# A change to a kernel

A Trainium2 kernel in Tile for eight cores. Each change is traced through the code before it is run; then its result is given, and at the end why.

## The reference

~~~python
import jax, jax.numpy as jnp
from jax import lax
import numpy as np
D_MODEL = 1024
BATCH = 1
SEQ = 2048
DEPTH = 1
CHUNK = 64
MEM_LEN = 256
D_CONV = 3 * D_MODEL // 8
CONV_K = 31
D_POOL = 3 * D_MODEL // 8
POOL_WINDOWS = (2, 4, 8, 16)
N_POOL_GROUPS = len(POOL_WINDOWS)
POOL_GROUP = D_POOL // N_POOL_GROUPS
D_MEM = D_MODEL - D_CONV - D_POOL
N_MEM_HEADS = 4
MEM_HEAD_DIM = D_MEM // N_MEM_HEADS
D_MIX = D_CONV + D_POOL + D_MEM
D_IN = 2 * D_CONV + D_POOL + D_MEM
D_FF = 11 * D_MODEL // 4
FFN_K = 3
LN_EPS = 1e-5
DEEPNORM_ALPHA = (2.0 * DEPTH) ** 0.25
DEEPNORM_BETA = (8.0 * DEPTH) ** -0.25
kernel_name = "hybrid_conv_pool_memxattn_deepnorm_encoder"
def layer_norm(x, g, b):
    xf = x.astype(jnp.float32)
    mu = jnp.mean(xf, axis=-1, keepdims=True)
    var = jnp.mean(jnp.square(xf - mu), axis=-1, keepdims=True)
    return ((xf - mu) * lax.rsqrt(var + LN_EPS) * g.astype(jnp.float32) + b.astype(jnp.float32)).astype(x.dtype)
def causal_depthwise_conv(u, w, b):
    k, c = w.shape
    y = lax.conv_general_dilated(
        u, w[:, None, :].astype(u.dtype), window_strides=(1,), padding=[(k - 1, 0)],
        dimension_numbers=("NWC", "WIO", "NWC"), feature_group_count=c)
    return y + b.astype(u.dtype)
def pool_mixer(u, w_pool, scale):
    s = u.shape[1]
    uf = u.astype(jnp.float32)
    c = jnp.cumsum(uf, axis=1)
    maxw = max(POOL_WINDOWS)
    cp = jnp.pad(c, ((0, 0), (maxw, 0), (0, 0)))
    t1 = jnp.arange(1, s + 1, dtype=jnp.float32)[:, None]
    outs = []
    for g, w in enumerate(POOL_WINDOWS):
        lo, hi = g * POOL_GROUP, (g + 1) * POOL_GROUP
        win_sum = c[:, :, lo:hi] - cp[:, maxw - w:maxw - w + s, lo:hi]
        outs.append(win_sum / jnp.minimum(t1, float(w)) - uf[:, :, lo:hi])
    d = jnp.stack(outs, axis=2).astype(u.dtype)
    y = jnp.einsum("bsgc,gcd->bsgd", d, w_pool).reshape(u.shape)
    return y * scale
def memory_cross_attention(q, mem, w_mk, w_mv):
    b, s, _ = q.shape
    m = mem.shape[1]
    qh = q.reshape(b, s, N_MEM_HEADS, MEM_HEAD_DIM)
    kh = (mem @ w_mk).reshape(b, m, N_MEM_HEADS, MEM_HEAD_DIM)
    vh = (mem @ w_mv).reshape(b, m, N_MEM_HEADS, MEM_HEAD_DIM)
    scores = jnp.einsum("bshd,bmhd->bhsm", qh, kh).astype(jnp.float32) * (MEM_HEAD_DIM ** -0.5)
    probs = jax.nn.softmax(scores, axis=-1).astype(vh.dtype)
    o = jnp.einsum("bhsm,bmhd->bshd", probs, vh)
    return o.reshape(b, s, D_MEM)
def mixer(x, mem, w_in, conv_w, conv_b, conv_ln_g, conv_ln_b, pool_w, pool_scale, w_mk, w_mv, w_out):
    h = x @ w_in
    a_val = h[..., :D_CONV]
    a_gate = h[..., D_CONV:2 * D_CONV]
    p_in = h[..., 2 * D_CONV:2 * D_CONV + D_POOL]
    q = h[..., 2 * D_CONV + D_POOL:]
    a = a_val * jax.nn.sigmoid(a_gate)
    a = causal_depthwise_conv(a, conv_w, conv_b)
    a = jax.nn.silu(layer_norm(a, conv_ln_g, conv_ln_b))
    p = pool_mixer(p_in, pool_w, pool_scale)
    mo = memory_cross_attention(q, mem, w_mk, w_mv)
    return jnp.concatenate([a, p, mo], axis=-1) @ w_out
def conv_ffn(x, w_up, ffn_conv_w, ffn_conv_b, w_down):
    u = causal_depthwise_conv(x @ w_up, ffn_conv_w, ffn_conv_b)
    g = u[..., :D_FF]
    v = u[..., D_FF:]
    return (jax.nn.silu(g) * v) @ w_down
def setup_float32(seed: int = 0) -> dict:
    key = jax.random.key(0)
    ks = jax.random.split(key, 24)
    f32 = jnp.float32
    nrm = lambda k, shape, s: jax.random.normal(k, shape, f32) * s
    L = DEPTH
    return {
        "x": nrm(ks[0], (BATCH, SEQ, D_MODEL), 1.0),
        "mem": nrm(ks[1], (BATCH, MEM_LEN, D_MODEL), 1.0),
        "ln0_g": 1.0 + nrm(ks[2], (D_MODEL,), 0.02),
        "ln0_b": nrm(ks[3], (D_MODEL,), 0.02),
        "w_in": nrm(ks[4], (L, D_MODEL, D_IN), D_MODEL ** -0.5),
        "conv_w": nrm(ks[5], (L, CONV_K, D_CONV), CONV_K ** -0.5),
        "conv_b": nrm(ks[6], (L, D_CONV), 0.02),
        "conv_ln_g": 1.0 + nrm(ks[7], (L, D_CONV), 0.02),
        "conv_ln_b": nrm(ks[8], (L, D_CONV), 0.02),
        "pool_w": nrm(ks[9], (L, N_POOL_GROUPS, POOL_GROUP, POOL_GROUP), POOL_GROUP ** -0.5),
        "pool_scale": 1.0 + nrm(ks[10], (L, D_POOL), 0.1),
        "w_mk": nrm(ks[11], (L, D_MODEL, D_MEM), D_MODEL ** -0.5),
        "w_mv": nrm(ks[12], (L, D_MODEL, D_MEM), D_MODEL ** -0.5 * DEEPNORM_BETA),
        "w_out": nrm(ks[13], (L, D_MIX, D_MODEL), D_MIX ** -0.5 * DEEPNORM_BETA),
        "ln1_g": 1.0 + nrm(ks[14], (L, D_MODEL), 0.02),
        "ln1_b": nrm(ks[15], (L, D_MODEL), 0.02),
        "w_up": nrm(ks[16], (L, D_MODEL, 2 * D_FF), D_MODEL ** -0.5),
        "ffn_conv_w": nrm(ks[17], (L, FFN_K, 2 * D_FF), FFN_K ** -0.5),
        "ffn_conv_b": nrm(ks[18], (L, 2 * D_FF), 0.02),
        "w_down": nrm(ks[19], (L, D_FF, D_MODEL), D_FF ** -0.5 * DEEPNORM_BETA),
        "ln2_g": 1.0 + nrm(ks[20], (L, D_MODEL), 0.02),
        "ln2_b": nrm(ks[21], (L, D_MODEL), 0.02),
    }
def reference_float32(x, mem, ln0_g, ln0_b, w_in, conv_w, conv_b, conv_ln_g, conv_ln_b, pool_w, pool_scale,
              w_mk, w_mv, w_out, ln1_g, ln1_b, w_up, ffn_conv_w, ffn_conv_b, w_down, ln2_g, ln2_b):
    x = layer_norm(x, ln0_g, ln0_b)
    for l in range(DEPTH):
        y = mixer(x, mem, w_in[l], conv_w[l], conv_b[l], conv_ln_g[l], conv_ln_b[l],
                  pool_w[l], pool_scale[l], w_mk[l], w_mv[l], w_out[l])
        x = layer_norm(DEEPNORM_ALPHA * x + y, ln1_g[l], ln1_b[l])
        y = conv_ffn(x, w_up[l], ffn_conv_w[l], ffn_conv_b[l], w_down[l])
        x = layer_norm(DEEPNORM_ALPHA * x + y, ln2_g[l], ln2_b[l])
    return x
_drawn_inputs = setup_float32
def setup_float32(seed=0):
    import zlib
    import numpy as np
    out = dict(_drawn_inputs(seed))
    spreads = {}
    factors = {'mem': 3.846,
     'ln0_g': 2.669,
     'ln0_b': 2.992,
     'conv_b': 7.414,
     'conv_ln_g': 40.429,
     'conv_ln_b': 44.094,
     'w_mk': 4.455,
     'w_mv': 3.731,
     'ln1_g': 2.757,
     'ln1_b': 2.748,
     'ffn_conv_b': 6.926,
     'ln2_g': 8.744,
     'ln2_b': 8.128}
    for name, (base, spread) in spreads.items():
        noise = np.random.default_rng([zlib.crc32(name.encode()), seed]).standard_normal(out[name].shape)
        drawn = base * np.exp(spread * noise) if base else spread * noise
        out[name] = __import__('jax').numpy.asarray(drawn.astype(out[name].dtype))
    for name, factor in factors.items():
        out[name] = (out[name] * factor).astype(out[name].dtype)
    return out
def setup_inputs():
    return {k: jnp.asarray(v).astype(jnp.bfloat16) for k, v in setup_float32(0).items()}
def reference(**inputs):
    out = reference_float32(**{k: v.astype(jnp.float32) for k, v in inputs.items()})
    return jax.tree.map(lambda v: v.astype(jnp.bfloat16), out)
~~~

## The kernel

This version passes the check below. Parts that the changes do not touch are left out, as marked.

~~~python
from contextlib import ExitStack
import ml_dtypes
import numpy as np
from concourse import bass, mybir
from concourse.libnrt import (
    PhysicalAddress,
    get_dma_mask_from_physical,
    logical_to_physical_core_id,
)
A = mybir.AluOpType
F = mybir.ActivationFunctionType
E = mybir.EngineType
BF = mybir.dt.bfloat16
F32 = mybir.dt.float32
AX = mybir.AxisListType
ALPHA = 2.0 ** 0.25
EPS = 1e-5
WINDOWS = (2, 4, 8, 16)
KC = 31
T = 256
HALO = 32
NW = T + HALO
# ... lines 23 to 25 left out
def _pool_tables():
# ... lines 27 to 29 left out
    for g, w in enumerate(WINDOWS):
# ... lines 31 to 45 left out
def _peer(arm, rank):
    logical = arm.logical - arm.logical % 8 + rank
    return logical_to_physical_core_id(logical, arm.node_id_4, trn_type="TRN2")
def _mask(src, dst):
    return get_dma_mask_from_physical(src, dst)
def _send(tcc, arm, rank, dst, src, sem):
    me, to = int(arm) % 128, _peer(arm, rank)
    pa = PhysicalAddress.from_phys(to)
    tcc.remote_dma(
        dst,
        src,
        remote_sem=sem,
        pid=pa.pnc,
        routing_id=pa.rid,
        dma_engine_mask=_mask(me, to),
    )
def _arrivals(arm, ranks):
    me = int(arm) % 128
    return sum(bin(_mask(_peer(arm, r), me)).count("1") for r in ranks)
def kernel(tc, ins, outs):
# ... lines 66 to 73 left out
    t_i4 = nc.inline_tensor(np.tile(np.eye(32), (4, 1)).astype(bf16), name="t_i4")
    pm = np.concatenate([np.tile(np.eye(128 // g), (g, g)) / g for g in (2, 4)], axis=1)
    t_pm = nc.inline_tensor(pm.astype(np.float32), name="t_pm")
    hm = np.ones((8, 128), np.float32)
    hm[0] = 0
    t_hm = nc.inline_tensor(hm, name="t_hm")
    ctx = ExitStack()
    cp = ctx.enter_context(tc.sbuf_pool(name="const", bufs=1))
    ev = ctx.enter_context(tc.sbuf_pool(name="work", bufs=2))
    ps = ctx.enter_context(tc.psum_pool(name="ps", bufs=8))
    pid = nc.sync.partition_id()
    def ct(shape, dt, name):
        return cp.tile(shape, dt, name=name)
    early = ExitStack()
    ep = early.enter_context(tc.sbuf_pool(name="early", bufs=1))
    def et(shape, dt, name):
        return ep.tile(shape, dt, name=name)
    x = ins["x"][0]
    xt = [et([128, 1024], BF, f"xt{i}") for i in range(2)]
    xh = et([32, 1024], BF, "xh")
    ident = ct([128, 128], BF, "ident")
    mem_t = [et([128, 1024], BF, f"mem{i}") for i in range(2)]
    wk = et([128, 8, 256], BF, "wk")
    wv = et([128, 8, 256], BF, "wv")
# ... lines 98 to 104 stand in the diff
    wo = ins["w_out"][0].rearrange("(k p) n -> k p n", p=128)
    tb0 = et([128, 4, 256], BF, "tb0")
    tb1 = et([128, 4, 128], BF, "tb1")
    tbh = et([128, 4, 256], BF, "tbh")
# ... lines 109 to 165 stand in the diff
    def load_up(b):
        t = ev.tile([128, 8, 2, 256], BF, name="wup", bufs=6)
        for h in range(2):
            nc.sync.dma_start(out=t[:, :, h, :], in_=wup_src[:, :, h, 256 * b : 256 * (b + 1)])
        wup.append(t)
    def load_down(a, b):
        nc.sync.dma_start(out=wd[:, a:b], in_=wd_src[:, a:b])
    def bank(shape=(128, 1024)):
        return ps.tile(list(shape), BF, name="pt", tag="b")
    def mmbank(shape=(128, 512)):
        return ps.tile(list(shape), F32, name="mm", tag="b")
    def finish_stats(mv, n, eps):
        nc.vector.tensor_scalar(out=mv[:n, 2:3], in0=mv[:n, 1:2], scalar1=eps, scalar2=None, op0=A.add)
        nc.gpsimd.tensor_tensor(out=mv[:n, 3:4], in0=mv[:n, 2:3], in1=half[:n], op=A.pow)
    def stats(chunks, n=128, eps=EPS):
        st = ev.tile([128, 2, 6], F32, name="st", bufs=4)
        mv = ev.tile([128, 6], F32, name="mv", bufs=4)
        for i, c in enumerate(chunks):
            nc.vector.bn_stats(out=st[:n, i], in_=c)
        nc.vector.bn_aggr(out=mv[:n, 0:2], in_=st[:n, 0 : len(chunks)])
        finish_stats(mv, n, eps)
        return mv[:n, 0:1], mv[:n, 3:4], mv
    def minus_mu_rs(mv, n=128):
        nc.vector.scalar_tensor_tensor(out=mv[:n, 4:5], in0=mv[:n, 0:1], scalar=-1.0, in1=mv[:n, 3:4], op0=A.mult, op1=A.mult)
        return mv[:n, 4:5]
# ... lines 191 to 223 stand in the diff
        for k in range(8):
            nc.tensor.transpose(p_[:, 128 * k : 128 * k + 128], mem_t[i][:, 128 * k : 128 * k + 128], ident[:])
        nc.scalar.activation(
            out=memT[:, :, 128 * i : 128 * i + 128], in_=p_[:].rearrange("p (k t) -> p k t", k=8), func=F.Copy
        )
    kT = et([128, 2, 256], BF, "kT")
    vv = et([128, 2, 256], BF, "vv")
    p_ = mmbank()
    for c in range(2):
        for k in range(8):
            nc.tensor.matmul(p_[:, 256 * c : 256 * c + 256], wk[:, k, 128 * c : 128 * c + 128], memT[:, k, :],
                             start=(k == 0), stop=(k == 7))
    nc.scalar.activation(out=kT[:].rearrange("p a b -> p (a b)"), in_=p_[:], func=F.Copy)
    for kk in range(0, 8, 2):
        p_ = bank()
        for k in (kk, kk + 1):
            o = 512 * (k - kk)
            for i in range(2):
                nc.tensor.transpose(p_[:, o + 32 + 128 * i : o + 160 + 128 * i],
                                    xn[i][:, 128 * k : 128 * k + 128], ident[:])
            nc.tensor.transpose(p_[:, o : o + 32], xhn[:, 128 * k : 128 * k + 128], ident[0:32, 0:32])
        for k in (kk, kk + 1):
            o = 512 * (k - kk)
            g_, b_ = gb("ln0", k)
            if kk % 4:
# ... lines 249 to 273 stand in the diff
    nc.vector.tensor_scalar(
        out=wT[:], in0=p_[:, 0:96].rearrange("p (q k) -> p q k", k=32)[:, :, 0:KC],
        scalar1=0.5, scalar2=None, op0=A.mult,
    )
    nc.gpsimd.tensor_tensor(
        out=Wd[:],
        in0=i4[:].unsqueeze(1).to_broadcast([128, 3 * KC, 32]),
# ... lines 281 to 301 stand in the diff
        for k in range(8):
# ... lines 303 to 321 stand in the diff
        for c in range(2):
            for hh in range(2):
                nc.tensor.matmul(S[hh][:, 256 * c : 256 * c + 256],
                                 qT[64 * hh : 64 * hh + 64, c, 128 * t : 128 * t + 128],
                                 kT[64 * hh : 64 * hh + 64, c, :], start=True, stop=True)
        sm = ev.tile([128, 4, 4], F32, name="sm")
        for hh in range(2):
            nc.vector.tensor_reduce(out=sm[:, 0, 2 * hh : 2 * hh + 2], in_=S[hh][:].rearrange("p (c m) -> p c m", c=2),
                                    axis=AX.X, op=A.max)
            nc.vector.tensor_scalar(out=sm[:, 1, 2 * hh : 2 * hh + 2], in0=sm[:, 0, 2 * hh : 2 * hh + 2], scalar1=-0.125,
                                    scalar2=None, op0=A.mult)
            for c in range(2):
                j = 2 * hh + c
                nc.scalar.activation(out=P[t][:, j, :], in_=S[hh][:, 256 * c : 256 * c + 256], func=F.Exp,
                                     scale=0.125, bias=sm[:, 1, j : j + 1], accum_out=sm[:, 2, j : j + 1])
        nc.vector.reciprocal(out=sm[:, 3, :], in_=sm[:, 2, :])
        for j in range(4):
            nc.vector.tensor_scalar(out=P[t][:, j, :], in0=P[t][:, j, :], scalar1=sm[:, 3, j : j + 1],
# ... lines 340 to 359 stand in the diff
        for q in range(3):
            nc.tensor.transpose(p_[:, 128 * q : 128 * q + 128], yT[:, q, 128 * t : 128 * t + 128], ident[:])
        mu, rs, _ = stats([p_[:, 0:384]])
# ... lines 363 to 376 stand in the diff
        for j in range(4):
            for m in range(2):
                o = 128 * (2 * j + m)
                nc.tensor.transpose(p_[:, o : o + 128], P[t][:, j, 128 * m : 128 * m + 128], ident[:])
        if t:
# ... lines 382 to 393 stand in the diff
            for hh in range(2):
                j = 2 * hh + c
                nc.tensor.matmul(p_[64 * hh : 64 * hh + 64, 256 * c : 256 * c + 256],
# ... lines 397 to 412 stand in the diff
    nc.vector.tensor_copy(out=fv[:].rearrange("p v c -> p (v c)"), in_=p_[:, 0:176])
    nc.vector.tensor_scalar(out=fv[:, :, 22:44], in0=fv[:, :, 22:44], scalar1=1.0 / ALPHA, scalar2=None, op0=A.mult)
    EPS1 = EPS / ALPHA**2
    x1T = ct([128, 8, 256], BF, "x1T")
    xn1 = [ct([128, 1024], BF, f"xn1{i}") for i in range(2)]
    zb = {}
    def out_mm(t, n, ks, start, stop):
        if start:
            zb[t, n] = mmbank()
        p_ = zb[t, n]
        for j, k in enumerate(ks):
            nc.tensor.matmul(p_[:], mixT[:, k, 128 * t : 128 * t + 128], w_out[:, k, 512 * n : 512 * n + 512],
                             start=(start and j == 0), stop=(stop and k == ks[-1]))
            if start and j == 0:
                for i in range(4):
# ... lines 428 to 441 stand in the diff
                k = 4 * n + i
                nc.tensor.transpose(p_[:, 128 * i : 128 * i + 128], xn1[t][:, 128 * k : 128 * k + 128], ident[:])
            for i in range(4):
                k = 4 * n + i
                g_, b_ = gb("ln1", k)
                dst, src = x1T[:, k, 128 * t : 128 * t + 128], p_[:, 128 * i : 128 * i + 128]
                if n == 0:
# ... lines 449 to 457 stand in the diff
    wd = lp.tile([128, 22, 1024], BF, name="wd")
    load_down(0, 6)
    u01 = ct([128, 2, 22, 2], F32, "u01")
    ulast = ct([128, 88], BF, "ulast")
    uprev = ct([128, 88], BF, "uprev")
    nc.vector.memset(uprev[:], 0.0)
    ul4 = ulast[:].rearrange("p (h i t) -> p h i t", h=2, t=2)
    NP = 6
    banks = {}
    def up_mm(i, lo, hi):
        if i not in banks:
            banks[i] = mmbank()
        w = wup[i // 2]
        for h in range(2):
            for k in (0, 4, 1, 5, 2, 6, 3, 7):
                nc.tensor.matmul(banks[i][:, 256 * h + lo : 256 * h + hi],
                                 w[:, k, h, 128 * (i % 2) : 128 * (i % 2) + 128], x1T[:, k, lo:hi],
                                 start=(k == 0), stop=(k == 7))
    def up_post(i):
        u = banks.pop(i)[:].rearrange("p (h t) -> p h t", h=2)
        nc.vector.tensor_copy(out=u01[:, :, i, :], in_=u[:, :, 0:2])
        nc.vector.tensor_copy(out=ul4[:, :, i, :], in_=u[:, :, 254:256])
        acc = []
        for h in range(2):
            c = 22 * h + i
            a = ev.tile([128, 256], F32, name=f"acc{h}", bufs=2)
            nc.scalar.activation(out=a[:], in_=u[:, h, :], func=F.Identity, scale=fv[:, 2, c : c + 1], bias=fv[:, 3, c : c + 1])
            nc.vector.scalar_tensor_tensor(out=a[:, 1:256], in0=u[:, h, 0:255], scalar=fv[:, 1, c : c + 1],
                                           in1=a[:, 1:256], op0=A.mult, op1=A.add)
            r = ev.tile([128, 256], BF, name=f"accb{h}", bufs=3)
            nc.vector.scalar_tensor_tensor(out=r[:, 2:256], in0=u[:, h, 0:254], scalar=fv[:, 0, c : c + 1],
                                           in1=a[:, 2:256], op0=A.mult, op1=A.add)
            acc.append(r)
        sg = ev.tile([128, 256], BF, name="sg", bufs=3)
# ... lines 492 to 497 stand in the diff
            load_up(6)
            load_up(7)
            load_down(6, 12)
        if i == 6:
            load_up(8)
            load_up(9)
            load_up(10)
            load_down(12, 22)
        if i < NP:
            up_mm(i, 128, 256)
        else:
            up_mm(i, 0, 256)
        up_post(i)
    with tc.collective(replica_groups=GROUPS, shared_outs=[uprev[:]], sems=1) as tcc:
        for arm in tc.SwitchCoreId([E.Pool]):
            r = arm.logical % 8
            if r < 7:
                _send(tcc, arm, r + 1, uprev[:], ulast[:], tcc.sems[0])
            else:
                tcc.wait_entry_barrier(synchronizes=[uprev[:]])
            if r > 0:
                tcc.wait_inc(tcc.sems[0], _arrivals(arm, [r - 1]), acquire=[uprev[:]])
    V = ct([128, 44, 4], F32, "V")
    fix = ct([128, 44, 2], F32, "fix")
    tmp = ct([128, 44, 2], F32, "tmp")
    nc.vector.tensor_copy(out=V[:, :, 2:4], in_=u01[:].rearrange("p h i t -> p (h i) t"))
    nc.vector.tensor_copy(out=V[:, :, 0:2], in_=uprev[:].rearrange("p (c t) -> p c t", t=2))
    def fvb(v):
        return fv[:, v, :].unsqueeze(2).to_broadcast([128, 44, 2])
    nc.vector.tensor_tensor(out=fix[:], in0=V[:, :, 0:2], in1=fvb(0), op=A.mult)
    nc.vector.tensor_tensor(out=tmp[:], in0=V[:, :, 1:3], in1=fvb(1), op=A.mult)
    nc.vector.tensor_tensor(out=fix[:], in0=fix[:], in1=tmp[:], op=A.add)
    nc.vector.tensor_tensor(out=tmp[:], in0=V[:, :, 2:4], in1=fvb(2), op=A.mult)
    nc.vector.tensor_tensor(out=fix[:], in0=fix[:], in1=tmp[:], op=A.add)
    nc.vector.tensor_tensor(out=fix[:], in0=fix[:], in1=fvb(3), op=A.add)
# ... lines 533 to 591 stand in the diff
                    if i == 0:
                        tcc.wait_entry_barrier(synchronizes=[every[i][:]])
# ... lines 594 to 602 stand in the diff
~~~

## The check

Each version is built for the chip and then run in the instruction-level simulator with its race detector on. The run must end, and the outputs must be finite and agree with the reference within bounds. A version can fail by a data race, a semaphore race, a deadlock, NaN or inf, wrong values, a read of memory that it has not written, or a refusal by the build. The simulator fills memory that was never written with NaN and refuses most reads of bytes that still belong to an earlier tile. Tile gives a tile its slot at its first write; tiles of one tag take their slots in the order in which the code first writes them, while other ready work may be reordered; a deadlock over slots is found when the kernel is built.

## Change 1, to the kernel above

~~~diff
--- before.py
+++ after.py
@@ -98,7 +98,8 @@
     w_in = et([128, 8, 1408], BF, "w_in")
     wi = ins["w_in"][0].rearrange("(k p) n -> p k n", p=128)
     hmask = ct([128, 1], F32, "hmask")
-    vec = et([48, 128], BF, "vec")
+    vecA = et([16, 128], BF, "vecA")
+    vecB = et([28, 128], BF, "vecB")
     cw = et([32, 384], BF, "cw")
     i4 = et([128, 32], BF, "i4")
     w_out = et([128, 8, 1024], BF, "w_out")
@@ -109,57 +110,53 @@
     wp = et([96, 6, 128], BF, "wp")
     fvec = et([44, 4, 128], BF, "fvec")
     pmat = ct([128, 256], F32, "pmat")
+    def small(eng, dst, nm):
+        src = ins[nm][:] if nm.startswith("ln0") else ins[nm][0]
+        eng.dma_start(out=dst, in_=src.rearrange("(r f) -> r f", f=128))
+    wiv = lambda a, b, lo, hi: nc.sync.dma_start(out=w_in[:, a:b, lo:hi], in_=wi[:, a:b, lo:hi])
+    vrow = {"ln0_g": 0, "ln0_b": 8, "ln1_g": 0, "ln1_b": 8, "conv_b": 16, "conv_ln_g": 19, "conv_ln_b": 22, "pool_scale": 25}
     nc.scalar.dma_start(out=ident[:], in_=t_id[:, :])
     nc.scalar.dma_start(out=mem_t[0][:], in_=ins["mem"][0, 0:128, :])
     for i in range(2):
         nc.sync.dma_start(out=xt[i][:], in_=x[bass.ds(pid * 256 + 128 * i, 128), :])
     nc.sync.dma_start(out=xh[:], in_=x[bass.ds((pid * 256 + 2016) % 2048, 32), :])
+    for nm in ("ln0_g", "ln0_b"):
+        small(nc.scalar, vecA[vrow[nm] : vrow[nm] + 8, :], nm)
     nc.sync.dma_start(out=mem_t[1][:], in_=ins["mem"][0, 128:256, :])
     nc.sync.dma_start(out=wk[:], in_=ins["w_mk"][0].rearrange("(k p) n -> p k n", p=128))
+    nc.scalar.dma_start(out=cw[:KC, :], in_=ins["conv_w"][0])
+    nc.sync.dma_start(out=i4[:], in_=t_i4[:, :])
     for k in range(0, 8, 2):
-        nc.sync.dma_start(out=w_in[:, k : k + 2, 0:768], in_=wi[:, k : k + 2, 0:768])
+        wiv(k, k + 2, 0, 768)
+    for nm, n in (("conv_b", 3), ("conv_ln_g", 3), ("conv_ln_b", 3), ("pool_scale", 3), ("ln1_g", 8), ("ln1_b", 8)):
+        small(nc.sync, vecB[vrow[nm] : vrow[nm] + n, :], nm)
+    nc.sync.dma_start(out=hmask[:], in_=t_hm[bass.ds(pid, 1), :].rearrange("o p -> p o"))
+    wiv(0, 8, 1152, 1408)
     nc.sync.dma_start(out=wv[:], in_=ins["w_mv"][0].rearrange("(k p) n -> p k n", p=128))
-    nc.sync.dma_start(out=w_in[:, :, 1152:1408], in_=wi[:, :, 1152:1408])
-    nc.sync.dma_start(out=w_in[:, :, 768:1152], in_=wi[:, :, 768:1152])
-    nc.sync.dma_start(out=hmask[:], in_=t_hm[bass.ds(pid, 1), :].rearrange("o p -> p o"))
+    wiv(0, 8, 768, 1152)
     nc.sync.dma_start(
         out=tb0[:].rearrange("p g t -> p (g t)"),
         in_=t_b0[bass.ds((pid + 7) // 8 * 128, 128), :],
     )
     nc.sync.dma_start(out=tb1[:].rearrange("p g t -> p (g t)"), in_=t_b1[:, :])
     nc.sync.dma_start(out=tbh[:].rearrange("p g t -> p (g t)"), in_=t_bh[:, :])
+    nc.vector.memset(wp[:], 0.0)
+    pw = ins["pool_w"][0]
+    for slot, g, lo, n, at in (
+        (0, 0, 0, 96, 0), (1, 1, 0, 32, 96), (2, 1, 32, 64, 0),
+        (3, 2, 0, 64, 64), (4, 2, 64, 32, 0), (5, 3, 0, 96, 32),
+    ):
+        nc.sync.dma_start(out=wp[:, slot, at : at + n], in_=pw[g, :, lo : lo + n])
     nc.sync.dma_start(out=w_out[:, 3:8], in_=wo[3:8].rearrange("k p n -> p k n"))
     nc.sync.dma_start(out=w_out[:, 0], in_=wo[0])
     nc.sync.dma_start(out=w_out[32:128, 1], in_=wo[1][0:96])
     nc.sync.dma_start(out=w_out[0:32, 1], in_=wo[1][96:128])
     nc.sync.dma_start(out=w_out[64:128, 2], in_=wo[2][0:64])
     nc.sync.dma_start(out=w_out[0:64, 2], in_=wo[2][64:128])
-    row = 0
-    vrow = {}
-    for nm, n in (
-        ("ln0_g", 8), ("ln0_b", 8), ("ln1_g", 8), ("ln1_b", 8),
-        ("conv_b", 3), ("conv_ln_g", 3), ("conv_ln_b", 3), ("pool_scale", 3),
-    ):
-        src = ins[nm][:] if nm.startswith("ln0") else ins[nm][0]
-        nc.gpsimd.dma_start(out=vec[row : row + n, :], in_=src.rearrange("(r f) -> r f", f=128))
-        vrow[nm] = row
-        row += n
-    nc.gpsimd.dma_start(out=cw[:KC, :], in_=ins["conv_w"][0])
-    nc.gpsimd.dma_start(out=i4[:], in_=t_i4[:, :])
+    nc.sync.dma_start(out=fvec[:, 0:3, :], in_=ins["ffn_conv_w"][0].rearrange("k (c f) -> c k f", f=128))
+    nc.sync.dma_start(out=fvec[:, 3, :], in_=ins["ffn_conv_b"][0].rearrange("(c f) -> c f", f=128))
     half = ct([128, 1], F32, "half")
     nc.vector.memset(half[:], -0.5)
-    nc.vector.memset(wp[:], 0.0)
-    rows = {}
-    for nm in ("ln1_g", "ln1_b", "ln2_g", "ln2_b"):
-        rows[nm] = ct([128, 1024], BF, "row_" + nm)
-        nc.sync.dma_start(out=rows[nm][:], in_=ins[nm][0].partition_broadcast(128))
-    rowp = {}
-    for nm in ("ln2_g", "ln2_b"):
-        for G in (2, 4):
-            w, n = 1024 // G, 128 // G
-            rowp[nm, G] = ct([128, w], BF, f"row_{nm}_{G}")
-            for q in range(G):
-                nc.vector.tensor_copy(out=rowp[nm, G][n * q : n * q + n, :], in_=rows[nm][n * q : n * q + n, w * q : w * q + w])
     wup_src = ins["w_up"][0].rearrange("(k p) (h n) -> p k h n", p=128, h=2)
     wd_src = ins["w_down"][0].rearrange("(k p) n -> p k n", p=128)
     wup = []
@@ -191,33 +188,31 @@
     def normalize(dst, src, mu, rs):
         nc.vector.tensor_scalar(out=dst, in0=src, scalar1=mu, scalar2=rs, op0=A.subtract, op1=A.mult)
     def gb(nm, k):
-        return (v_t[:, vrow[nm + "_g"] + k : vrow[nm + "_g"] + k + 1], v_t[:, vrow[nm + "_b"] + k : vrow[nm + "_b"] + k + 1])
-    v_t = ct([128, 48], F32, "v_t")
+        v = v_a if nm == "ln0" else v_t
+        return (v[:, vrow[nm + "_g"] + k : vrow[nm + "_g"] + k + 1], v[:, vrow[nm + "_b"] + k : vrow[nm + "_b"] + k + 1])
+    v_a = ct([128, 16], F32, "v_a")
+    v_t = ct([128, 28], F32, "v_t")
     vr = ct([128, 3, 3], F32, "vr")
     wT = ct([128, 3, KC], BF, "wT")
     Wd = et([128, 3 * KC, 32], BF, "Wd")
     fv = ct([128, 4, 44], F32, "fv")
+    region = ctx.enter_context(ExitStack())
+    region.enter_context(tc.manual_schedule(engines={E.PE, E.Pool}))
     warm = bank()
-    for _ in range(24):
+    for _ in range(40):
         nc.tensor.transpose(warm[:, 0:128], ident[:], ident[:])
     xn = [et([128, 1024], BF, f"xn{i}") for i in range(2)]
     xhn = et([32, 1024], BF, "xhn")
     x0T = et([128, 8, NW], BF, "x0T")
-    sq = et([32, 1024], BF, "sq")
-    hs = et([32, 8], F32, "hs")
-    for i in range(2):
-        mu, rs, _ = stats([xt[i][:, 0:512], xt[i][:, 512:1024]])
-        if i == 0:
-            nc.scalar.activation(out=sq[:], in_=xh[:], func=F.Copy, accum_out=hs[:, 0:1])
-            nc.scalar.activation(out=hs[:, 1:2], in_=hs[:, 0:1], func=F.Copy, scale=-1.0 / 1024)
-            nc.scalar.activation(out=sq[:], in_=xh[:], func=F.Square, bias=hs[:, 1:2], accum_out=hs[:, 2:3])
-        normalize(xn[i][:], xt[i][:], mu, rs)
-    nc.vector.tensor_scalar(out=hs[:, 3:4], in0=hs[:, 2:3], scalar1=1.0 / 1024, scalar2=EPS, op0=A.mult, op1=A.add)
-    nc.gpsimd.tensor_tensor(out=hs[:, 4:5], in0=hs[:, 3:4], in1=half[:32], op=A.pow)
-    nc.vector.tensor_scalar(out=xhn[:], in0=xh[:], scalar1=hs[:, 1:2], scalar2=hs[:, 4:5], op0=A.add, op1=A.mult)
+    lay = [(xt[0], xn[0], 128), (xt[1], xn[1], 128), (xh, xhn, 32)]
+    st0 = []
+    for src, dst, n in lay:
+        st0.append(stats([src[:n, 0:512], src[:n, 512:1024]], n))
+    for (src, dst, n), (mu, rs, _) in zip(lay, st0):
+        normalize(dst[:n, :], src[:n, :], mu, rs)
     p_ = bank()
-    nc.tensor.transpose(p_[:, 0:44], vec[0:44, :], ident[0:44, 0:44])
-    nc.vector.tensor_copy(out=v_t[:, 0:44], in_=p_[:, 0:44])
+    nc.tensor.transpose(p_[:, 0:16], vecA[:], ident[0:16, 0:16])
+    nc.vector.tensor_copy(out=v_a[:], in_=p_[:, 0:16])
     memT = et([128, 8, 256], BF, "memT")
     for i in range(2):
         p_ = bank()
@@ -249,25 +244,6 @@
                 nc.vector.tensor_scalar(out=x0T[:, k, :], in0=p_[:, o : o + NW], scalar1=g_, scalar2=b_, op0=A.mult, op1=A.add)
             else:
                 nc.scalar.activation(out=x0T[:, k, :], in_=p_[:, o : o + NW], func=F.Identity, scale=g_, bias=b_)
-    a2T = et([128, 3, NW], BF, "a2T")
-    gl = [mmbank() for _ in range(6)]
-    for n, k in enumerate((0, 2, 1, 3, 4, 6, 5, 7)):
-        for c in (3, 0, 4, 1, 5, 2):
-            nc.tensor.matmul(gl[c][:, :NW], w_in[:, k, 128 * c : 128 * c + 128], x0T[:, k, :], start=(n == 0), stop=(n == 7))
-    for q in range(3):
-        tg = ev.tile([128, NW], BF, name="tg")
-        nc.scalar.activation(out=tg[:], in_=gl[3 + q][:, :NW], func=F.Tanh, scale=0.5)
-        nc.vector.scalar_tensor_tensor(out=a2T[:, q, :], in0=tg[:], scalar=1.0, in1=gl[q][:, :NW], op0=A.add, op1=A.mult)
-    nc.vector.tensor_scalar(out=a2T[:, :, 0:HALO], in0=a2T[:, :, 0:HALO], scalar1=hmask[:, 0:1], scalar2=None, op0=A.mult)
-    cb = vrow["conv_b"]
-    for q in range(3):
-        for j in range(4):
-            i = (j - q) % 4
-            nc.vector.tensor_copy(
-                out=vr[32 * j : 32 * j + 32, :, q],
-                in_=v_t[32 * i : 32 * i + 32, cb : cb + 9].rearrange("p (v q) -> p v q", q=3)[:, :, q],
-            )
-    nc.vector.tensor_scalar(out=v_t[:, 41:44], in0=v_t[:, 41:44], scalar1=1.0 / ALPHA, scalar2=None, op0=A.mult)
     p_ = bank()
     for q in range(3):
         nc.tensor.transpose(p_[:, 32 * q : 32 * q + KC], cw[0:KC, 128 * q : 128 * q + 128], ident[0:KC, 0:KC])
@@ -281,21 +257,16 @@
         in1=wT[:].rearrange("p q k -> p (q k)").unsqueeze(2).to_broadcast([128, 3 * KC, 32]),
         op=A.mult,
     )
-    pw = ins["pool_w"][0]
-    for slot, g, lo, n, at in (
-        (0, 0, 0, 96, 0), (1, 1, 0, 32, 96), (2, 1, 32, 64, 0),
-        (3, 2, 0, 64, 64), (4, 2, 64, 32, 0), (5, 3, 0, 96, 32),
-    ):
-        nc.gpsimd.dma_start(out=wp[:, slot, at : at + n], in_=pw[g, :, lo : lo + n])
-    nc.gpsimd.dma_start(out=fvec[:, 0:3, :], in_=ins["ffn_conv_w"][0].rearrange("k (c f) -> c k f", f=128))
-    nc.gpsimd.dma_start(out=fvec[:, 3, :], in_=ins["ffn_conv_b"][0].rearrange("(c f) -> c f", f=128))
-    nc.gpsimd.dma_start(out=pmat[:], in_=t_pm[:, :])
-    p_ = mmbank()
-    for c in range(2):
-        for k in range(8):
-            nc.tensor.matmul(p_[:, 256 * c : 256 * c + 256], memT[:, k, 128 * c : 128 * c + 128], wv[:, k, :],
-                             start=(k == 0), stop=(k == 7))
-    nc.scalar.activation(out=vv[:].rearrange("p a b -> p (a b)"), in_=p_[:], func=F.Copy)
+    a2T = et([128, 3, NW], BF, "a2T")
+    gl = [mmbank() for _ in range(6)]
+    for n, k in enumerate((0, 2, 1, 3, 4, 6, 5, 7)):
+        for c in (3, 0, 4, 1, 5, 2):
+            nc.tensor.matmul(gl[c][:, :NW], w_in[:, k, 128 * c : 128 * c + 128], x0T[:, k, :], start=(n == 0), stop=(n == 7))
+    for q in range(3):
+        tg = ev.tile([128, NW], BF, name="tg")
+        nc.scalar.activation(out=tg[:], in_=gl[3 + q][:, :NW], func=F.Tanh, scale=0.5)
+        nc.vector.scalar_tensor_tensor(out=a2T[:, q, :], in0=tg[:], scalar=1.0, in1=gl[q][:, :NW], op0=A.add, op1=A.mult)
+    nc.vector.tensor_scalar(out=a2T[:, :, 0:HALO], in0=a2T[:, :, 0:HALO], scalar1=hmask[:, 0:1], scalar2=None, op0=A.mult)
     qT = et([128, 2, 256], BF, "qT")
     p_ = mmbank()
     for c in range(2):
@@ -303,19 +274,25 @@
             nc.tensor.matmul(p_[:, 256 * c : 256 * c + 256], w_in[:, k, 1152 + 128 * c : 1280 + 128 * c],
                              x0T[:, k, HALO:], start=(k == 0), stop=(k == 7))
     nc.scalar.activation(out=qT[:].rearrange("p a b -> p (a b)"), in_=p_[:], func=F.Copy)
-    mixT = et([128, 8, 256], BF, "mixT")
-    cbk = [mmbank() for _ in range(3)]
-    for k in range(KC):
-        for i in range(4):
-            for q in range(3):
-                j = (i + q) % 4
-                nc.tensor.matmul(cbk[q][32 * j : 32 * j + 32, 0:256],
-                                 Wd[32 * i : 32 * i + 32, q * KC + k, :],
-                                 a2T[32 * i : 32 * i + 32, q, 2 + k : 2 + k + 256],
-                                 start=(k == 0), stop=(k == KC - 1), tile_position=(32 * i, 32 * j))
-    yT = et([128, 3, 256], BF, "yT")
+    p_ = mmbank()
+    for c in range(2):
+        for k in range(8):
+            nc.tensor.matmul(p_[:, 256 * c : 256 * c + 256], memT[:, k, 128 * c : 128 * c + 128], wv[:, k, :],
+                             start=(k == 0), stop=(k == 7))
+    nc.scalar.activation(out=vv[:].rearrange("p a b -> p (a b)"), in_=p_[:], func=F.Copy)
+    p_ = bank()
+    nc.tensor.transpose(p_[:, 0:28], vecB[:], ident[0:28, 0:28])
+    nc.vector.tensor_copy(out=v_t[:], in_=p_[:, 0:28])
+    cb = vrow["conv_b"]
     for q in range(3):
-        nc.scalar.activation(out=yT[:, q, :], in_=cbk[q][:, 0:256], func=F.Identity, bias=vr[:, 0, q : q + 1])
+        for j in range(4):
+            i = (j - q) % 4
+            nc.vector.tensor_copy(
+                out=vr[32 * j : 32 * j + 32, :, q],
+                in_=v_t[32 * i : 32 * i + 32, cb : cb + 9].rearrange("p (v q) -> p v q", q=3)[:, :, q],
+            )
+    ps_ = vrow["pool_scale"]
+    nc.vector.tensor_scalar(out=v_t[:, ps_ : ps_ + 3], in0=v_t[:, ps_ : ps_ + 3], scalar1=1.0 / ALPHA, scalar2=None, op0=A.mult)
     P = [et([128, 4, 256], BF, f"P{t}") for t in range(2)]
     for t in range(2):
         S = [mmbank() for _ in range(2)]
@@ -340,20 +317,28 @@
                                     scalar2=1.0 / ALPHA, op0=A.mult, op1=A.mult)
     dummy = et([1, 2], F32, "dummy")
     nc.scalar.activation(out=dummy[:, 0:1], in_=sm[0:1, 2, 3:4], func=F.Silu)
+    mixT = et([128, 8, 256], BF, "mixT")
+    cbk = [mmbank() for _ in range(3)]
+    for k in range(KC):
+        for i in range(4):
+            for q in range(3):
+                j = (i + q) % 4
+                nc.tensor.matmul(cbk[q][32 * j : 32 * j + 32, 0:256],
+                                 Wd[32 * i : 32 * i + 32, q * KC + k, :],
+                                 a2T[32 * i : 32 * i + 32, q, 2 + k : 2 + k + 256],
+                                 start=(k == 0), stop=(k == KC - 1), tile_position=(32 * i, 32 * j))
+    yT = et([128, 3, 256], BF, "yT")
+    for q in range(3):
+        nc.scalar.activation(out=yT[:, q, :], in_=cbk[q][:, 0:256], func=F.Identity, bias=vr[:, 0, q : q + 1])
     pp = [et([128, 384], BF, f"pp{t}") for t in range(2)]
     ph = et([128, 96], BF, "ph")
-    for t in range(2):
+    def pool_in(t):
         p_ = mmbank()
         for k in range(8):
             nc.tensor.matmul(p_[:, 0:384], x0T[:, k, HALO + 128 * t : HALO + 128 * t + 128], w_in[:, k, 768:1152],
                              start=(k == 0), stop=(k == 7))
         nc.scalar.activation(out=pp[t][:], in_=p_[:, 0:384], func=F.Copy)
-    p_ = mmbank()
-    for k in range(8):
-        for g in range(4):
-            nc.tensor.matmul(p_[32 * g : 32 * g + 32, 0:96], x0T[:, k, 0:HALO], w_in[:, k, 768 + 96 * g : 864 + 96 * g],
-                             start=(k == 0), stop=(k == 7), tile_position=(0, 32 * g))
-    nc.vector.tensor_scalar(out=ph[:], in0=p_[:, 0:96], scalar1=hmask[:, 0:1], scalar2=None, op0=A.mult)
+    pool_in(0)
     yn = []
     for t in range(2):
         p_ = bank()
@@ -363,14 +348,13 @@
         y_ = ev.tile([128, 384], BF, name="yn")
         normalize(y_[:], p_[:, 0:384], mu, rs)
         yn.append(y_)
-    dT = et([96, 4, 256], BF, "dT")
-    for g in range(4):
-        p_ = mmbank()
-        nc.tensor.matmul(p_[0:96, 0:256], pp[0][:, 96 * g : 96 * g + 96], tb0[:, g, :], start=True, stop=False)
-        nc.tensor.matmul(p_[0:96, 128:256], pp[1][:, 96 * g : 96 * g + 96], tb1[:, g, :], start=False, stop=False,
-                         skip_group_check=True)
-        nc.tensor.matmul(p_[0:96, 0:256], ph[:], tbh[:, g, :], start=False, stop=True)
-        nc.vector.tensor_copy(out=dT[:, g, :], in_=p_[0:96, 0:256])
+    pool_in(1)
+    p_ = mmbank()
+    for k in range(8):
+        for g in range(4):
+            nc.tensor.matmul(p_[32 * g : 32 * g + 32, 0:96], x0T[:, k, 0:HALO], w_in[:, k, 768 + 96 * g : 864 + 96 * g],
+                             start=(k == 0), stop=(k == 7), tile_position=(0, 32 * g))
+    nc.vector.tensor_scalar(out=ph[:], in0=p_[:, 0:96], scalar1=hmask[:, 0:1], scalar2=None, op0=A.mult)
     PT = et([128, 8, 256], BF, "PT")
     for t in range(2):
         p_ = bank()
@@ -382,12 +366,22 @@
             nc.vector.tensor_copy(out=PT[:, :, 128 * t : 128 * t + 128], in_=p_[:].rearrange("p (j t) -> p j t", j=8))
         else:
             nc.scalar.activation(out=PT[:, :, 128 * t : 128 * t + 128], in_=p_[:].rearrange("p (j t) -> p j t", j=8), func=F.Copy)
-    for c, parts in enumerate((((0, 0), (1, 1)), ((2, 1), (3, 2)), ((4, 2), (5, 3)))):
+    dT = et([96, 4, 256], BF, "dT")
+    for g in range(4):
         p_ = mmbank()
-        for n, (slot, g) in enumerate(parts):
-            nc.tensor.matmul(p_[:, 0:256], wp[:, slot, :], dT[:, g, :], start=(n == 0), stop=(n == 1))
-        nc.scalar.activation(out=mixT[:, 3 + c, :], in_=p_[:, 0:256], func=F.Copy,
-                             scale=v_t[:, vrow["pool_scale"] + c : vrow["pool_scale"] + c + 1])
+        nc.tensor.matmul(p_[0:96, 0:256], pp[0][:, 96 * g : 96 * g + 96], tb0[:, g, :], start=True, stop=False)
+        nc.tensor.matmul(p_[0:96, 128:256], pp[1][:, 96 * g : 96 * g + 96], tb1[:, g, :], start=False, stop=False,
+                         skip_group_check=True)
+        nc.tensor.matmul(p_[0:96, 0:256], ph[:], tbh[:, g, :], start=False, stop=True)
+        nc.vector.tensor_copy(out=dT[:, g, :], in_=p_[0:96, 0:256])
+    for t in range(2):
+        p2 = bank()
+        for q in range(3):
+            nc.tensor.transpose(p2[:, 128 * q : 128 * q + 128], yn[t][:, 128 * q : 128 * q + 128], ident[:])
+        for q in range(3):
+            nc.scalar.activation(out=mixT[:, q, 128 * t : 128 * t + 128], in_=p2[:, 128 * q : 128 * q + 128], func=F.Silu,
+                                 scale=vr[:, 1, q : q + 1], bias=vr[:, 2, q : q + 1])
+    nc.gpsimd.tensor_scalar(out=w_out[:, 0:3], in0=w_out[:, 0:3], scalar1=1.0 / ALPHA, scalar2=None, op0=A.mult)
     p_ = mmbank()
     for c in range(2):
         for m in range(2):
@@ -397,16 +391,22 @@
                                  vv[:, m, 128 * c + 64 * hh : 128 * c + 64 * hh + 64], PT[:, 2 * j + m, :],
                                  start=(m == 0), stop=(m == 1))
     nc.vector.tensor_copy(out=mixT[:, 6:8, :].rearrange("p a b -> p (a b)"), in_=p_[:])
-    for t in range(2):
-        p2 = bank()
-        for q in range(3):
-            nc.tensor.transpose(p2[:, 128 * q : 128 * q + 128], yn[t][:, 128 * q : 128 * q + 128], ident[:])
-        for q in range(3):
-            nc.scalar.activation(out=mixT[:, q, 128 * t : 128 * t + 128], in_=p2[:, 128 * q : 128 * q + 128], func=F.Silu,
-                                 scale=vr[:, 1, q : q + 1], bias=vr[:, 2, q : q + 1])
-    nc.gpsimd.tensor_scalar(out=w_out[:, 0:3], in0=w_out[:, 0:3], scalar1=1.0 / ALPHA, scalar2=None, op0=A.mult)
+    for c, parts in enumerate((((0, 0), (1, 1)), ((2, 1), (3, 2)), ((4, 2), (5, 3)))):
+        p_ = mmbank()
+        for n, (slot, g) in enumerate(parts):
+            nc.tensor.matmul(p_[:, 0:256], wp[:, slot, :], dT[:, g, :], start=(n == 0), stop=(n == 1))
+        nc.scalar.activation(out=mixT[:, 3 + c, :], in_=p_[:, 0:256], func=F.Copy,
+                             scale=v_t[:, vrow["pool_scale"] + c : vrow["pool_scale"] + c + 1])
     for b in range(6):
         load_up(b)
+    nc.sync.dma_start(out=pmat[:], in_=t_pm[:, :])
+    rows = {}
+    for nm in ("ln2_g", "ln2_b"):
+        for G in (2, 4):
+            w, n = 1024 // G, 128 // G
+            rows[nm, G] = ct([128, w], BF, f"row_{nm}_{G}")
+            for q in range(G):
+                nc.sync.dma_start(out=rows[nm, G][n * q : n * q + n, :], in_=ins[nm][0][w * q : w * q + w].partition_broadcast(n))
     p_ = bank()
     for v in range(4):
         nc.tensor.transpose(p_[:, 44 * v : 44 * v + 44], fvec[:, v, :], ident[0:44, 0:44])
@@ -428,14 +428,13 @@
                     nc.tensor.matmul(p_[:, 128 * i : 128 * i + 128],
                                      x0T[:, 4 * n + i, HALO + 128 * t : HALO + 128 * t + 128], ident[:],
                                      start=False, stop=False, skip_group_check=True)
-    for t in range(2):
-        for n in range(2):
-            out_mm(t, n, (3, 4, 5, 6, 7, 0, 1, 2), True, True)
+    def ln1(t):
         z = [zb[t, n] for n in range(2)]
         mu, rs, mv = stats([z[0][:], z[1][:]], eps=EPS1)
         nmr = minus_mu_rs(mv)
         normalize(xn1[t][:, 0:512], z[0][:], mu, rs)
         nc.scalar.activation(out=xn1[t][:, 512:1024], in_=z[1][:], func=F.Identity, scale=rs, bias=nmr)
+    def ln1_T(t):
         for n in range(2):
             p_ = bank()
             for i in range(4):
@@ -449,9 +448,16 @@
                     nc.vector.tensor_scalar(out=dst, in0=src, scalar1=g_, scalar2=b_, op0=A.mult, op1=A.add)
                 else:
                     nc.scalar.activation(out=dst, in_=src, func=F.Identity, scale=g_, bias=b_)
-    x1 = xn1[1]
-    nc.gpsimd.tensor_tensor(out=x1[:], in0=x1[:], in1=rows["ln1_g"][:], op=A.mult)
-    nc.gpsimd.tensor_tensor(out=x1[:], in0=x1[:], in1=rows["ln1_b"][:], op=A.add)
+    order = (3, 4, 5, 6, 7, 0, 1, 2)
+    for n in range(2):
+        out_mm(0, n, order, True, True)
+    ln1(0)
+    out_mm(1, 0, order, True, True)
+    out_mm(1, 1, order[:5], True, False)
+    ln1_T(0)
+    out_mm(1, 1, order[5:], False, True)
+    ln1(1)
+    region.close()
     early.close()
     lp = ctx.enter_context(tc.sbuf_pool(name="late", bufs=1, reuse_waits="tile"))
     hT = lp.tile([128, 22, 256], BF, name="hT")
@@ -492,6 +498,8 @@
         nc.scalar.activation(out=sg[:, 2:256], in_=acc[0][:, 2:256], func=F.Silu)
         nc.gpsimd.tensor_tensor(out=hT[:, i, 2:256], in0=sg[:, 2:256], in1=acc[1][:, 2:256], op=A.mult)
     for i in range(NP):
+        if i == 3:
+            ln1_T(1)
         up_mm(i, 0, 128)
     for i in range(22):
         if i == 2:
@@ -533,59 +541,35 @@
     sgx = ct([128, 22, 2], F32, "sgx")
     nc.scalar.activation(out=sgx[:], in_=fix[:, 0:22, :], func=F.Silu)
     nc.vector.tensor_tensor(out=hT[:, :, 0:2], in0=sgx[:], in1=fix[:, 22:44, :], op=A.mult)
-    PIECES = ((128, 1), (64, 2), (32, 4), (0, 4))
+    PIECES = ((192, 2), (128, 2), (64, 2), (32, 4), (0, 4))
     every = [lp.tile([128, 8, 1024 // G], BF, name=f"every{i}") for i, (_, G) in enumerate(PIECES)]
-    ot = [lp.tile([128, 1024 // G], BF, name=f"ot{i}") for i, (_, G) in enumerate(PIECES)]
     ov = out[0].rearrange("(r t) d -> t r d", r=8)
-    def down(i):
-        t0, G = PIECES[i]
-        n, w = 128 // G, 1024 // G
-        if G == 1:
-            z = lp.tile([128, 1024], F32, name="z")
-            zz = [z[:, 512 * c : 512 * c + 512] for c in range(2)]
-            for c in range(2):
-                p_ = mmbank()
-                for k in range(22):
-                    nc.tensor.matmul(p_[:], hT[:, k, t0 : t0 + 128], wd[:, k, 512 * c : 512 * c + 512],
-                                     start=(k == 0), stop=(k == 21))
-                nc.vector.tensor_tensor(out=zz[c], in0=x1[:, 512 * c : 512 * c + 512], in1=p_[:], op=A.add)
-            mu, rs, _ = stats(zz, eps=EPS1)
-            zz = [z[:]]
-            gr, br = rows["ln2_g"], rows["ln2_b"]
-        else:
-            p_ = mmbank()
-            for k in range(22):
-                for c in range(G):
-                    nc.tensor.matmul(p_[n * c : n * c + n, 0:w], hT[:, k, t0 : t0 + n], wd[:, k, w * c : w * c + w],
-                                     start=(k == 0), stop=(k == 21), tile_position=(0, n * c))
-                if k == 0:
-                    for m in range(w // 128):
-                        for c in range(G):
-                            nc.tensor.matmul(p_[n * c : n * c + n, 128 * m : 128 * m + 128],
-                                             x1T[:, c * w // 128 + m, t0 : t0 + n], ident[:], start=False, stop=False,
-                                             tile_position=(0, n * c), skip_group_check=True)
-            st = ev.tile([128, 6], F32, name="st2")
-            mv = ev.tile([128, 8], F32, name="mv2")
-            nc.vector.bn_stats(out=st[:], in_=p_[:, 0:w])
-            nc.vector.bn_aggr(out=mv[:, 0:2], in_=st[:])
-            nc.vector.scalar_tensor_tensor(out=mv[:, 1:2], in0=mv[:, 0:1], scalar=mv[:, 0:1], in1=mv[:, 1:2], op0=A.mult, op1=A.add)
-            c_ = mmbank()
-            o = 128 * (G // 4)
-            nc.tensor.matmul(c_[:, 0:2], pmat[:, o : o + 128], mv[:, 0:2], start=True, stop=True)
-            nc.vector.tensor_copy(out=mv[:, 2:4], in_=c_[:, 0:2])
-            nc.vector.scalar_tensor_tensor(out=mv[:, 4:5], in0=mv[:, 2:3], scalar=mv[:, 2:3], in1=mv[:, 3:4], op0=A.mult, op1=A.subtract)
-            nc.vector.tensor_scalar(out=mv[:, 5:6], in0=mv[:, 4:5], scalar1=-1.0, scalar2=EPS1, op0=A.mult, op1=A.add)
-            nc.gpsimd.tensor_tensor(out=mv[:, 6:7], in0=mv[:, 5:6], in1=half[:], op=A.pow)
-            mu, rs = mv[:, 2:3], mv[:, 6:7]
-            zz = [p_[:, 0:w]]
-            gr, br = rowp["ln2_g", G], rowp["ln2_b", G]
-        zg = lp.tile([128, w], F32, name=f"zg{i}")
-        nc.vector.scalar_tensor_tensor(out=zg[:], in0=zz[0], scalar=mu, in1=gr[:], op0=A.subtract, op1=A.mult)
-        nc.vector.scalar_tensor_tensor(out=ot[i][:], in0=zg[:], scalar=rs, in1=br[:], op0=A.mult, op1=A.add)
+    pz = {}
+    def down_stats(i):
+        G = PIECES[i][1]
+        st = ev.tile([128, 6], F32, name="st2")
+        mv = ev.tile([128, 8], F32, name="mv2")
+        nc.vector.bn_stats(out=st[:], in_=pz[i][:, 0 : 1024 // G])
+        nc.vector.bn_aggr(out=mv[:, 0:2], in_=st[:])
+        nc.vector.scalar_tensor_tensor(out=mv[:, 1:2], in0=mv[:, 0:1], scalar=mv[:, 0:1], in1=mv[:, 1:2], op0=A.mult, op1=A.add)
+        return mv
+    def down_norm(i, mv):
+        G = PIECES[i][1]
+        w = 1024 // G
+        c_ = mmbank()
+        o = 128 * (G // 4)
+        nc.tensor.matmul(c_[:, 0:2], pmat[:, o : o + 128], mv[:, 0:2], start=True, stop=True)
+        nc.vector.tensor_copy(out=mv[:, 2:4], in_=c_[:, 0:2])
+        nc.vector.scalar_tensor_tensor(out=mv[:, 4:5], in0=mv[:, 2:3], scalar=mv[:, 2:3], in1=mv[:, 3:4], op0=A.mult, op1=A.subtract)
+        nc.vector.tensor_scalar(out=mv[:, 5:6], in0=mv[:, 4:5], scalar1=-1.0, scalar2=EPS1, op0=A.mult, op1=A.add)
+        nc.gpsimd.tensor_tensor(out=mv[:, 6:7], in0=mv[:, 5:6], in1=half[:], op=A.pow)
+        zg = ev.tile([128, w], F32, name=f"zg{G}", bufs=1)
+        nc.vector.scalar_tensor_tensor(out=zg[:], in0=pz[i][:, 0:w], scalar=mv[:, 2:3], in1=rows["ln2_g", G][:], op0=A.subtract, op1=A.mult)
+        nc.vector.scalar_tensor_tensor(out=every[i][:, 0], in0=zg[:], scalar=mv[:, 6:7], in1=rows["ln2_b", G][:], op0=A.mult, op1=A.add)
     with tc.collective(replica_groups=GROUPS, shared_outs=[e[:] for e in every], sems=len(PIECES), stream="down") as tcc:
-        for i, (t0, G) in enumerate(PIECES):
+        def gather(i):
+            t0, G = PIECES[i]
             n, w = 128 // G, 1024 // G
-            down(i)
             for arm in tc.SwitchCoreId([E.Pool, E.SP, E.Activation]):
                 r = arm.logical % 8
                 if r == 0:
@@ -594,9 +578,30 @@
                     tcc.wait_inc(tcc.sems[i], _arrivals(arm, range(1, 8)), acquire=[every[i][:]])
                     for c in range(G):
                         eng = (nc.sync, nc.scalar)[c % 2]
-                        dst = ov[t0 : t0 + n, :, w * c : w * c + w]
-                        eng.dma_start(out=dst[:, 0:1], in_=ot[i][n * c : n * c + n].unsqueeze(1))
-                        eng.dma_start(out=dst[:, 1:8], in_=every[i][n * c : n * c + n, 1:8])
+                        eng.dma_start(out=ov[t0 : t0 + n, :, w * c : w * c + w], in_=every[i][n * c : n * c + n])
                 else:
-                    _send(tcc, arm, 0, every[i][:, r], ot[i][:], tcc.sems[i])
+                    _send(tcc, arm, 0, every[i][:, r], every[i][:, 0], tcc.sems[i])
+        mv = None
+        for i, (t0, G) in enumerate(PIECES):
+            n, w = 128 // G, 1024 // G
+            pz[i] = p_ = mmbank()
+            with tc.manual_schedule(engines={E.PE, E.DVE}):
+                for k in range(22):
+                    for c in range(G):
+                        nc.tensor.matmul(p_[n * c : n * c + n, 0:w], hT[:, k, t0 : t0 + n], wd[:, k, w * c : w * c + w],
+                                         start=(k == 0), stop=(k == 21), tile_position=(0, n * c))
+                    if k == 0:
+                        for m in range(w // 128):
+                            for c in range(G):
+                                nc.tensor.matmul(p_[n * c : n * c + n, 128 * m : 128 * m + 128],
+                                                 x1T[:, c * w // 128 + m, t0 : t0 + n], ident[:], start=False, stop=False,
+                                                 tile_position=(0, n * c), skip_group_check=True)
+                    if k == 11 and i:
+                        down_norm(i - 1, mv)
+                mv = down_stats(i)
+            if i:
+                gather(i - 1)
+        with tc.manual_schedule(engines={E.PE, E.DVE}):
+            down_norm(len(PIECES) - 1, mv)
+        gather(len(PIECES) - 1)
     ctx.close()
~~~

### Trace

1. Inventory, in diff order.
   - Loads: `vec` [48,128] splits into `vecA` [16] and `vecB` [28]. Small DMAs leave Pool for SP/ACT, and `w_in` loads through `wiv`. The ln1 rows go, and `rowp` becomes `rows[nm, G]`.
   - `gb` picks `v_a` or `v_t`. A manual schedule for PE and Pool opens at `warm`, and halo statistics now use `stats`.
   - Matmul groups move: glu, `wv`, softmax before conv, pooling split by `pool_in`, Silu and the `w_out` scaling before the value matmuls.
   - `pmat` and `rows` load late. LN1 splits into `ln1` and `ln1_T`, with `ln1_T(1)` inside the up loop, after `early.close()`.
   - The tail has five pieces, `ot` is replaced by `every[i][:, 0]`, `down` splits in two, and `gather` trails by one piece. PSUM tag "b" (8 slots) serves throughout.

2. Do the vector rows match? `vecA` gets ln0_g at 0..7 and ln0_b at 8..15, all 16 rows. `vecB` gets ln1_g 0..7, ln1_b 8..15, conv_b 16..18, conv_ln_g 19..21, conv_ln_b 22..24 and pool_scale 25..27, all 28 rows. The transposes `vecA[:]`, `ident[0:16, 0:16]` and `vecB[:]`, `ident[0:28, 0:28]` have even output widths, so the word-pair rule for 2-byte transposes in the Trainium skill's PSUM page is met. `cb : cb + 9` is 16..24, and `ps_` covers 25..27. The scaling of `v_t` at `ps_` stands before the `mixT[:, 3 + c, :]` activation. Both `conv_b` in `vr` and its consumer `yT` follow the `v_t` copy.

3. Are the moved loads complete and legal? `wiv` covers columns 0..767 in four k pairs, then 1152..1407, then 768..1151: all 1408. `wp` is memset before its six DMAs, and Tile orders that overlap. `pid` is read on SP, and the `hmask` load using it remains on SP. No moved DMA casts (`pmat` is F32 from F32, the others BF), so HWDGE may carry them. For G=2, `rows` writes partitions 0..63 from columns 0..511 and 64..127 from 512..1023; for G=4, four 32-row blocks of 256 columns. These match what the old `rowp` copies produced. No printed line still uses `x1` or `rows["ln1_g"]`.

4. Halo statistics: `stats([src[:32, 0:512], src[:32, 512:1024]], 32)` writes `st[:32]` and `mv[:32]`, and `half[:32]` comes from an earlier memset. Three `mv` tiles live at once fit bufs=4. The `xhn` formula is the same (x-mu)*rs, with the biased variance from `bn_aggr`.

5. Can PE's fixed order run out of bank slots? Up to the conv, each bank is freed by ACT or DVE without a later PE instruction: `warm`, `vecA`, two memT, kT, four x0T, cw. Then six `gl` banks are open together; tanh and `scalar_tensor_tensor` free them after the last k. qT, vv, vecB, two S per t, and three `cbk` follow; `cbk` waits for `Wd`, which Pool makes from `wT`, itself made by the earlier cw transpose. All producers precede in PE order.

6. Does Pool's fixed order cross PE's? Pool: pow for xt0, xt1, xh; `Wd`; pow for yn 0 and 1; `w_out` scale; pow for ln1(0) and ln1(1). PE: x0T transposes need the first three; conv needs `Wd`; yn transposes need conv output; Silu transposes need the yn pow; `out_mm` needs the scale; `ln1_T(0)` needs ln1(0). Both lists follow one topological order, so there is no cycle.

7. Pool mixer and attention: `pp[0]`, `pp[1]` and `ph` are all written before the `dT` loop, and `PT` before the value matmuls. `yn` has two tiles in a two-buffer tag, read by the Silu transposes. Every `mixT` column (0..2, 3..5, 6..7) is written before `out_mm`.

8. LN1 by hand. `out_mm(0, 0..1)` opens two banks and `ln1(0)` reads them. `out_mm(1, 0)` opens a third. `out_mm(1, 1, order[:5], True, False)` opens a fourth with start at k=3 and no stop. `ln1_T(0)` uses two more: at most six. `out_mm(1, 1, order[5:], False, True)` finds `zb[1, 1]`, adds k=0,1,2 and stops at k=2. The residual identity is added only with `start and j == 0`, once. The intervening transposes sit in other banks, so they do not clear this group's bits.

9. Does `ln1_T(1)` read closed memory? It reads `xn1[1]`, `ident` and `v_t`, and writes `x1T`, all from `ct`, the const pool. `ln1(1)` has already run in code before `early.close()`. Slots: up banks 0,1,2, two transpose banks, up banks 3,4,5: eight. The two transpose banks are emptied by DVE and ACT; the zb banks are freed by `ln1(1)` without needing up matmuls. `up_mm(i, 0, 128)` reads only the `ln1_T(0)` columns, and `up_mm(i, 128, 256)` comes after `ln1_T(1)` in code.

10. Space: `every` was 16384+8192+4096+4096 = 32768 bytes and is now 3*8192+2*4096 = 32768. `ot`, `z` and the late `zg` disappear; `ev` gains 2048+1024. Const loses the four full rows, 8192. No growth overall.

11. Tail pieces: 192..255, 128..191, 64..127, 32..63, 0..31 cover 256 rows. For G=2 the outputs start at partitions 0 and 64, for G=4 at 0,32,64,96, so each `start` clears its own quadrants. The identity rows use `x1T` block `c * w // 128 + m`: 0..3 and 4..7 for G=2, pairs for G=4. The residual for the upper 128 rows now arrives through `x1T`, which already carries ln1's gain and bias.

12. Pipelining: trip 0 computes pz[0], mv0. Trip 1, at k=11, runs `down_norm(0)` with a separate `c_` bank inside pz[1]'s accumulation; another bank's start leaves pz[1]'s bits alone. Then `down_stats(1)` makes the second `mv2`; bufs=2 holds mv0 and mv1, and mv0's last reader precedes mv2's writer. Middle trip 3 normalizes piece 2 with `zg2`; trip 4 normalizes piece 3 with `zg4`; the last call follows the loop. Live banks: pz[i-1], pz[i], `c_`: three. Each `scalar_tensor_tensor` has one PSUM tensor input.

13. Is `every[i][:, 0]` safe as both source and gathered slot? DVE writes [:, 0] in `down_norm(i)`, before `gather(i)` in code, so Tile sees the source read on ranks 1..7 after the write. On rank 0, arrivals land in columns 1..7 only: `_send(... every[i][:, r], every[i][:, 0] ...)`. No rank writes a remote column 0. The output DMA reads all eight columns after `acquire=[every[i][:]]`, and its own overlap with DVE's column 0 is tracked. Shapes: source [n, 8, w], destination `ov[t0 : t0 + n, :, ...]` [n, 8, w].

14. Semaphores: five pieces, `sems=len(PIECES)` gives five, one per piece, each with ranks 1..7 counted once. Can rank 0's Pool wait block a pow others need? Rank 0's Pool may stall in `gather(i - 1)` before its next pow, but ranks 1..7 send without any result of rank 0, so the wait ends. The entry barrier remains for i == 0 on rank 0, where local DVE writes touch no peer's bytes. How `shared_outs` treats a local write within the collective is builder behaviour, not printed.

15. Weighing: no fault was followed to a failure. The riskiest new access is the local write of `every[i][:, 0]` inside a shared output; it is closed by the disjoint `every[i][:, r]`, r ≥ 1, and the acquire over the whole tile. Next is the fixed PE order, closed by steps 5, 6, 8 and 12. The forecast is a pass.

Verdict before the run: it passes the check (chance of passing: 79 in 100).

### Result

The version passed the check.

## Why change 1 passed

A near version gave wrong values:

~~~text
AssertionError: relative error 9.284546e-02 > 2e-2
assert 0.09284545666912743 < 0.02
~~~

From that version to this one:

~~~diff
--- before.py
+++ after.py
@@ -141,4 +141,5 @@
     nc.sync.dma_start(out=tb1[:].rearrange("p g t -> p (g t)"), in_=t_b1[:, :])
     nc.sync.dma_start(out=tbh[:].rearrange("p g t -> p (g t)"), in_=t_bh[:, :])
+    nc.vector.memset(wp[:], 0.0)
     pw = ins["pool_w"][0]
     for slot, g, lo, n, at in (
@@ -157,5 +158,4 @@
     half = ct([128, 1], F32, "half")
     nc.vector.memset(half[:], -0.5)
-    nc.vector.memset(wp[:], 0.0)
     wup_src = ins["w_up"][0].rearrange("(k p) (h n) -> p k h n", p=128, h=2)
     wd_src = ins["w_down"][0].rearrange("(k p) n -> p k n", p=128)
~~~

The place that could most easily have broken is the moved zeroing of `wp`. The six loads `out=wp[:, slot, at : at + n]` fill only part of each slot: slot 0 gets columns 0 to 95, slot 1 gets 96 to 127, slot 5 gets 32 to 127. The matmul on `wp[:, slot, :]` reads all 128 columns, so the rest must be zero and the loaded weights must survive.

In the passing version `nc.vector.memset(wp[:], 0.0)` stands before the loop of loads. Tile takes a write-after-write order from code order, so the loads wait for the memset and land on top of it.

In the near version the memset comes after the loads. Tile orders that overlap just as faithfully, the other way: the zeros land last and every pool weight is lost. Nothing races and nothing is unwritten. `mixT[:, 3 + c, :]` becomes zero, and the output stays finite but wrong, which fits `relative error 9.284546e-02 > 2e-2`. The two versions differ in that line alone. The rule comes from the code and from Tile's tracking of dependences.

Before the change the memset also stood ahead of the loads, which were then issued by `nc.gpsimd` further down.

On a chip. No chip run of this version is shown, and a pass in the simulator leaves that open.

The trace in hindsight. Step 3 decided it: "`wp` is memset before its six DMAs, and Tile orders that overlap" names the line and the order that the near version breaks.

Step 14 is false where it says "Rank 0's Pool may stall in `gather(i - 1)` before its next pow", as far as that means a stall at `tcc.wait_inc` and not the entry barrier at i == 0. `tcc.wait_inc` as written only declares the count and holds no engine; the later reads of `every[i]` wait. The step is also false where it says "ranks 1..7 send without any result of rank 0": rank 1's last piece reads `hT[:, :, 0:2]`, which is made from the `uprev` that rank 0 sent, but that send stands in the code before every `gather`. Its conclusion stands.

Step 10's 32768 bytes is right for both lists of pieces. Step 14 also left the treatment of a local write within `shared_outs` open as builder behaviour; the pass settles that for the checker only.

Two details are false without effect. In step 5, `warm` is not freed by ACT or DVE: only PE touches it. In step 12, not each `scalar_tensor_tensor` has a PSUM input: in the tail only the one that writes `zg` does.

To carry over. When loads that fill part of a tile move in the code past the memset that zeroes the whole tile, check that the memset still comes first: Tile keeps whichever order the code gives, so a late memset erases the data without any race.
